# A change to a kernel

A Trainium2 kernel in Tile. Each change is traced through the code before it is run; then its result is given, and at the end why.

## The inputs

From the reference program:

~~~python
D_MODEL = 2048
BATCH = 1
SEQ = 256
DEPTH = 2
A_WIDTH = D_MODEL // 2
A_HEADS = 8
A_HEAD_DIM = A_WIDTH // A_HEADS
GMLP_CHUNK = 128
B_WIDTH = D_MODEL // 2
B_HEAD_DIM = 128
B_HEADS = B_WIDTH // B_HEAD_DIM
HGRN_CHUNK = 64
C_HEAD_DIM = 128
C_HEADS = D_MODEL // C_HEAD_DIM
ATTN_BLOCK = 128
FFN_HIDDEN = ((8 * D_MODEL // 3 + 255) // 256) * 256
CONV_WIDTH = 3
RMS_EPS = 1e-6
N_AB = (DEPTH + 1) // 2
N_C = DEPTH // 2
AB_IN = 2 * A_WIDTH + 4 * B_WIDTH
C_IN = 4 * D_MODEL + C_HEADS
kernel_name = "hybrid_gmlp_hgrn2_fox_convffn"
_drawn_inputs = setup_inputs
def setup_inputs(seed: int = 0) -> dict:
    key = jax.random.key(seed)
    ks = jax.random.split(key, 20)
    f32 = jnp.float32
    def dense(k, shape, fan_in):
        return jax.random.normal(k, shape, f32) * (fan_in ** -0.5)
    def gain(k, shape):
        return 1.0 + 0.02 * jax.random.normal(k, shape, f32)
    def small(k, shape, s=0.02):
        return s * jax.random.normal(k, shape, f32)
    return {
        "x": jax.random.normal(ks[0], (BATCH, SEQ, D_MODEL), f32),
        "mix_norm": gain(ks[1], (DEPTH, D_MODEL)),
        "ab_w_in": dense(ks[2], (N_AB, D_MODEL, AB_IN), D_MODEL),
        "ab_sp_w": dense(ks[3], (N_AB, A_HEADS, GMLP_CHUNK, GMLP_CHUNK), GMLP_CHUNK),
        "ab_sp_b": small(ks[4], (N_AB, A_HEADS, GMLP_CHUNK)),
        "ab_v_norm": gain(ks[5], (N_AB, A_WIDTH)),
        "hgrn_gamma": small(ks[6], (DEPTH + 1, B_WIDTH)),
        "hgrn_o_norm": gain(ks[7], (N_AB, B_HEAD_DIM)),
        "ab_w_out": dense(ks[8], (N_AB, A_WIDTH + B_WIDTH, D_MODEL), A_WIDTH + B_WIDTH),
        "c_w_in": dense(ks[9], (N_C, D_MODEL, C_IN), D_MODEL),
        "c_b_f": small(ks[10], (N_C, C_HEADS), 0.1),
        "c_q_norm": gain(ks[11], (N_C, C_HEAD_DIM)),
        "c_k_norm": gain(ks[12], (N_C, C_HEAD_DIM)),
        "c_w_out": dense(ks[13], (N_C, D_MODEL, D_MODEL), D_MODEL),
        "ffn_norm": gain(ks[14], (DEPTH, D_MODEL)),
        "ffn_w_up": dense(ks[15], (DEPTH, D_MODEL, 2 * FFN_HIDDEN), D_MODEL),
        "ffn_conv_w": dense(ks[16], (DEPTH, CONV_WIDTH, 2 * FFN_HIDDEN), CONV_WIDTH),
        "ffn_conv_b": small(ks[17], (DEPTH, 2 * FFN_HIDDEN)),
        "ffn_w_down": dense(ks[18], (DEPTH, FFN_HIDDEN, D_MODEL), FFN_HIDDEN),
    }
def setup_inputs(seed=0):
    import zlib
    import numpy as np
    out = dict(_drawn_inputs(seed))
    spreads = {}
    factors = {'ab_sp_b': 5.729,
     'ab_v_norm': 7.688,
     'hgrn_gamma': 8.0,
     'hgrn_o_norm': 5.718,
     'c_b_f': 5.06,
     'c_q_norm': 8.0,
     'c_k_norm': 8.0,
     'ffn_norm': 2.862,
     'ffn_conv_b': 3.042}
    for name, (base, spread) in spreads.items():
        noise = np.random.default_rng([zlib.crc32(name.encode()), seed]).standard_normal(out[name].shape)
        drawn = base * np.exp(spread * noise) if base else spread * noise
        out[name] = __import__('jax').numpy.asarray(drawn.astype(out[name].dtype))
    for name, factor in factors.items():
        out[name] = (out[name] * factor).astype(out[name].dtype)
    return out
~~~

## The kernel

This version passes the check below.

~~~python
from contextlib import ExitStack
import concourse.bass as bass
import concourse.tile as tile
from concourse import mybir
from concourse._compat import with_exitstack
F32 = mybir.dt.float32
F32R = mybir.dt.float32r
AF = mybir.ActivationFunctionType
ALU = mybir.AluOpType
AX = mybir.AxisListType
P = 128
S = 256
D = 2048
KT = D // P
NH = 8
CH = 16
HID = 5632
HT = HID // P
GRP = 11
EPS = 1e-6
LEVELS = (64, 32, 16, 8, 4, 2, 1)
NL = len(LEVELS)
MCOLS = (NL + 2) * P
C_MIX, C_FFN, C_GAM = 0, 32, 64
C_ON, C_VN, C_QN, C_KN, C_BF = 88, 89, 97, 98, 99
C_CW = 100
C_CB = C_CW + 2 * 3 * 2 * HT
NPP = C_CB + 2 * 2 * HT
K_ID, K_TRI, K_CM, K_MSK = 0, 128, 256, 384
NK = K_MSK + NL * 64
LNEXP = "natural_log_exp_and_others"
TABLE = {AF.Ln: LNEXP, AF.Exp: LNEXP, AF.Sigmoid: "sigmoid_and_others",
         AF.Gelu: "gelu_and_others", AF.Silu: "silu_and_others"}
@with_exitstack
def tile_trunk(ctx: ExitStack, tc: tile.TileContext, x, pp_d, cst_d, mlev_d,
               w_v, w_f, w_g, w_i, w_q, w_u, w_abo, w_cf, w_cqkv, w_cg, w_co, w_up, w_dn, spw_d, spb_d, out):
    nc = tc.nc
    V, SC, PE = nc.vector, nc.scalar, nc.tensor
    cp = ctx.enter_context(tc.tile_pool(name="cp", bufs=1))
    wp = ctx.enter_context(tc.tile_pool(name="wp", bufs=4))
    apool = ctx.enter_context(tc.tile_pool(name="ap", bufs=KT))
    tp = ctx.enter_context(tc.tile_pool(name="tp", bufs=2))
    pm = ctx.enter_context(tc.tile_pool(name="pm", bufs=3, space=bass.MemoryType.PSUM))
    px = ctx.enter_context(tc.tile_pool(name="px", bufs=1, space=bass.MemoryType.PSUM))
    count = [0]
    def nm(base):
        count[0] += 1
        return f"{base}_{count[0]}"
    xT = []
    xload = []
    for c0, n in ((0, 2), (2, 2), (4, 4), (8, 4), (12, 4)):
        t = cp.tile([P, n, S], F32, tag=f"x{c0}", name=f"x{c0}")
        xload.append((t, c0, n))
        xT += [t[:, i] for i in range(n)]
    pp = cp.tile([P, NPP], F32, tag="pp", name="pp")
    cst = cp.tile([P, NK], F32, tag="cst", name="cst")
    ones = cp.tile([P, P], F32, tag="ones", name="ones")
    eps = cp.tile([P, 1], F32, tag="eps", name="eps")
    one1 = cp.tile([P, 1], F32, tag="one1", name="one1")
    SC.dma_start(pp[:, 0:C_CW], pp_d[:, 0:C_CW])
    for t, c0, n in xload:
        SC.dma_start(t, x[:, c0:c0 + n, :])
    V.memset(ones, 1.0)
    V.memset(eps, EPS)
    V.memset(one1, 1.0)
    ident = cst[:, K_ID:K_ID + P]
    order = mybir.DependencyInfo(mybir.DependencyClass.NoSync, mybir.DependencyReason.DATA)
    epoch = {"set": None, "load": None, "ops": []}
    def act(out_, in_, func, **kw):
        name = TABLE.get(func)
        if name is not None and name != epoch["set"]:
            ld = SC.preload_act_table_set(name)
            for o in epoch["ops"]:
                tc.add_manual_dep(ld.ins, o.ins.name, order, reason="table order")
            epoch.update(set=name, load=ld, ops=[ld])
        r = SC.activation(out_, in_, func, **kw)
        if name is not None:
            tc.add_manual_dep(r.ins, epoch["load"].ins.name, order, reason="table order")
            epoch["ops"].append(r)
        return r
    def bank(tag="px"):
        n = nm(tag)
        return px.tile([P, 512], F32, tag=tag, name=n, bufs=banks[tag])
    banks = {"px": 5}
    flight, queue = [], []
    def tick():
        while queue and len(flight) < depth[0]:
            flight.append(queue.pop(0))
        for g in list(flight):
            if next(g, flight) is flight:
                flight.remove(g)
    depth = [2]
    def drain():
        while flight or queue:
            tick()
    def weights(src, n):
        w = wp.tile([P, n], F32, tag="w", name=nm("w"), bufs=4)
        nc.sync.dma_start(w, src)
        wh = wp.tile([P, n], F32R, tag="wh", name=nm("wh"), bufs=3)
        SC.activation(wh, w, AF.Copy)
        wl = wp.tile([P, n], F32R, tag="wl", name=nm("wl"), bufs=3)
        V.tensor_tensor(wl, w, wh.bitcast(F32), ALU.subtract)
        return wh, wl
    def project(wsrc, acts, chunks=(8, 8), k0=0):
        ps = pm.tile([P, 512], F32, tag="pm", name=nm("pm"))
        nk = sum(chunks)
        done = 0
        for c in chunks:
            lo = (k0 + done) * P
            tick()
            wh, wl = weights(wsrc[:, lo:lo + c * P], c * P)
            for k in range(c):
                a = acts[done + k]
                first, last = done + k == 0, done + k == nk - 1
                PE.matmul(ps, wh[:, k * P:(k + 1) * P], a,
                          start=first, stop=False, skip_group_check=True)
                PE.matmul(ps[:, S:2 * S], wl[:, k * P:(k + 1) * P], a[:, 0:S],
                          start=False, stop=last, skip_group_check=True)
            done += c
        return ps
    def project_tok(wsrc, norm, feed=False):
        ps = [pm.tile([P, 512], F32, tag="pm", name=nm("pm")) for _ in range(2)]
        k = 0
        for c in ((1, 1) + (2,) * 7 if feed else (2,) * 8):
            if feed:
                for i in range(c):
                    norm.feed_split(k + i)
            tick()
            wh, wl = weights(wsrc[:, k * 512:(k + c) * 512], c * 512)
            for T in range(2):
                for i in range(c):
                    a = norm.a[k + i]
                    ah, al = a[:, T * P:(T + 1) * P], a[:, S + T * P:S + (T + 1) * P]
                    h, l = (t[:, i * 512:(i + 1) * 512] for t in (wh, wl))
                    PE.matmul(ps[T], ah, h, start=k + i == 0, stop=False)
                    PE.matmul(ps[T], ah, l, start=False, stop=False)
                    PE.matmul(ps[T], al, h, start=False, stop=k + i == KT - 1)
            if feed:
                for i in range(c):
                    norm.feed_square(k + i)
            k += c
        return ps
    def fold(ps):
        t = tp.tile([P, S], F32, tag="ev", name=nm("ev"), bufs=3)
        SC.activation(t, ps[:, S:2 * S], AF.Copy)
        V.tensor_tensor(t, ps[:, 0:S], t, ALU.add)
        return t
    def project_norm(wsrc, acts, R, out=None):
        t = fold(project(wsrc, acts))
        if out is None:
            out = t
        V.tensor_tensor(out, t, R, ALU.mult)
        return out
    def split(dst, src, gain=None):
        if gain is None:
            SC.activation(dst[:, 0:S], src, AF.Copy)
            V.tensor_tensor(dst[:, S:2 * S], src, dst[:, 0:S].bitcast(F32), ALU.subtract)
        else:
            SC.activation(dst[:, 0:S], src, AF.Copy, scale=gain)
            V.scalar_tensor_tensor(dst[:, S:2 * S], src, gain, dst[:, 0:S].bitcast(F32),
                                   ALU.mult, ALU.subtract)
    def rsq(dst, src, n):
        tag = "sq" if dst.shape[-1] == S else f"rm{len(dst.shape)}{dst.shape[-1]}"
        m = tp.tile(list(dst.shape), F32, tag=tag, name=nm("rm"))
        t = tp.tile(list(dst.shape), F32, tag=tag, name=nm("rt"))
        V.tensor_scalar(m, src, 1.0 / n, EPS, ALU.mult, ALU.add)
        act(dst, m, AF.Ln)
        act(dst, dst, AF.Exp, scale=-0.5)
        V.scalar_tensor_tensor(t, dst, -0.5, dst, ALU.mult, ALU.mult)
        V.tensor_tensor(t, t, m, ALU.mult)
        V.scalar_tensor_tensor(dst, t, 1.5, dst, ALU.add, ALU.mult)
    def sumsq(dst, src, sq):
        V.tensor_tensor(sq, src, src, ALU.mult)
        V.tensor_reduce(dst, sq.rearrange("p (h d) -> p h d", d=P), AX.X, ALU.add)
    class Norm:
        def __init__(self, col):
            self.col = col
            self.a = [None] * KT
            self.acc = cp.tile([P, S], F32, tag="acc", name=nm("acc"), bufs=2)
            self.n = 0
        def feed_split(self, k):
            a = apool.tile([P, 512], F32R, tag="a", name=nm("a"), bufs=KT)
            split(a, xT[k], pp[:, self.col + k:self.col + k + 1])
            self.a[k] = a
        def feed_square(self, k):
            if self.n == 0:
                SC.activation(self.acc, xT[k], AF.Square)
            else:
                sq = tp.tile([P, S], F32, tag="sq", name=nm("sq"))
                SC.activation(sq, xT[k], AF.Square)
                V.tensor_tensor(self.acc, self.acc, sq, ALU.add)
            self.n += 1
        def feed(self, k):
            self.feed_split(k)
            self.feed_square(k)
        def finish(self, tok=False):
            ps = bank()
            PE.matmul(ps[:, 0:S], ones, self.acc, start=True, stop=True)
            R = cp.tile([P, S], F32, tag="R", name=nm("R"), bufs=2)
            rsq(R, ps[:, 0:S], D)
            if not tok:
                return R
            p2 = bank()
            for T in range(2):
                PE.matmul(p2[:, 2 * T:2 * T + 2], self.acc[:, T * P:(T + 1) * P], ones[:, 0:2],
                          start=True, stop=True)
            Rt = cp.tile([P, 2], F32, tag="Rt", name=nm("Rt"), bufs=2)
            rsq(Rt, p2[:, 0:4].rearrange("p (t two) -> p t two", two=2)[:, :, 0], D)
            return R, Rt
    def add_x(m, ps):
        t = tp.tile([P, S], F32, tag="ev", name=nm("ev"), bufs=3)
        SC.activation(t, ps[:, S:2 * S], AF.Copy)
        V.tensor_tensor(xT[m], xT[m], ps[:, 0:S], ALU.add)
        V.tensor_tensor(xT[m], xT[m], t, ALU.add)
    def mixer_ab(norm):
        es = ExitStack()
        hp = es.enter_context(tc.tile_pool(name="hp", bufs=1))
        def quad(n):
            return hp.tile([P, 512], F32R, tag="two", name=nm(n), bufs=2 * NH + 1)
        def keep(n):
            return hp.tile([P, S], F32, tag="keep", name=nm(n), bufs=3 * NH)
        gv = []
        for g in range(2):
            ps = project_tok(w_v[g], norm, feed=g == 0)
            if g == 0:
                R, Rt = norm.finish(tok=True)
            v = hp.tile([P, 2, 512], F32, tag="tok", name=nm("gv"), bufs=2)
            for T in range(2):
                act(v[:, T], ps[T], AF.Gelu, scale=Rt[:, T:T + 1])
            gv.append(v)
        A = norm.a
        SC.dma_start(cst, cst_d)
        wt = hp.tile([P, 2, NH, P], F32, tag="QK", name="wt", bufs=2)
        SC.dma_start(wt[:, 0], spw_d)
        SC.dma_start(wt[:, 1], spb_d.partition_broadcast(P))
        M = hp.tile([P, MCOLS], F32R, tag="M", name="M")
        mst = hp.tile([P, MCOLS], F32, tag="QK", name="mst", bufs=2)
        SC.dma_start(mst, mlev_d)
        SC.dma_start(pp[:, C_CW:NPP], pp_d[:, C_CW:NPP])
        V.tensor_copy(M, mst)
        V.tensor_tensor(wt[:, 0], wt[:, 0], cst[:, K_TRI:K_TRI + P].unsqueeze(1)
                        .to_broadcast([P, NH, P]), ALU.mult)
        ss = hp.tile([P, 4 * NH], F32, tag="ss", name="ss")
        for g in range(2):
            for T in range(2):
                i = (2 * g + T) * 4
                j = hp.tile([P, 512], F32, tag="smk", name=nm("junk"), bufs=1)
                sumsq(ss[:, i:i + 4], gv[g][:, T], j)
        rsq(ss[:, 0:2 * NH], ss[:, 0:2 * NH], P)
        for g in range(2):
            for T in range(2):
                i = (2 * g + T) * 4
                v4 = gv[g][:, T].rearrange("p (h d) -> p h d", d=P)
                V.tensor_tensor(v4, v4, ss[:, i:i + 4].unsqueeze(2).to_broadcast([P, 4, P]), ALU.mult)
        mg = []
        for h in range(NH):
            ps = bank()
            for c in range(2):
                d0 = (h % 4) * P
                PE.matmul(ps[:, c * P:(c + 1) * P], gv[h // 4][:, c, d0:d0 + P], wt[:, 0, h],
                          start=True, stop=True)
            m = keep("mg")
            V.scalar_tensor_tensor(m.rearrange("p (c t) -> p c t", c=2),
                                   ps[:, 0:S].rearrange("p (c t) -> p c t", c=2),
                                   pp[:, C_VN + h:C_VN + h + 1],
                                   wt[:, 1, h].unsqueeze(1).to_broadcast([P, 2, P]),
                                   ALU.mult, ALU.add)
            mg.append(m)
        gam = pp[:, C_GAM:C_GAM + 3 * NH]
        gm = hp.tile([P, 4 * NH], F32, tag="gm", name="gm")
        mx, sm_, lb, omlb = (gm[:, i * NH:(i + 1) * NH] for i in range(4))
        ge = hp.tile([P, 3 * NH], F32, tag="ge", name="ge")
        g3 = [gam[:, i * NH:(i + 1) * NH] for i in range(3)]
        e3 = [ge[:, i * NH:(i + 1) * NH] for i in range(3)]
        V.tensor_tensor(mx, g3[0], g3[1], ALU.max)
        V.tensor_tensor(mx, mx, g3[2], ALU.max)
        for i in range(3):
            V.tensor_tensor(e3[i], g3[i], mx, ALU.subtract)
        act(ge, ge, AF.Exp)
        V.tensor_tensor(omlb, e3[1], e3[2], ALU.add)
        V.tensor_tensor(sm_, omlb, e3[0], ALU.add)
        V.reciprocal(sm_, sm_)
        V.tensor_tensor(omlb, omlb, sm_, ALU.mult)
        V.tensor_tensor(lb, e3[0], sm_, ALU.mult)
        V.tensor_scalar(lb, lb, 2.0 ** -63, None, ALU.max)
        lf, kq, sg = [], [], []
        for h in range(NH):
            z = project_norm(w_f[h], A, R)
            l = keep("lf")
            t = hp.tile([P, 2, S], F32, tag="two", name=nm("kq"), bufs=2 * NH + 1)
            act(l, z, AF.Sigmoid)
            act(t[:, 0], z, AF.Sigmoid, scale=-1.0)
            V.tensor_scalar(t[:, 0], t[:, 0], omlb[:, h:h + 1], None, ALU.mult)
            lf.append(l)
            kq.append(t)
        for h in range(NH):
            act(lf[h], lf[h], AF.Ln, bias=lb[:, h:h + 1], scale=omlb[:, h:h + 1])
        yB = [None] * KT
        def hgrn(h, itok):
            l, t = lf[h], kq[h]
            d0 = (h % 4) * P
            ps = bank()
            for T in range(2):
                PE.transpose(ps[:, T * P:(T + 1) * P], l[:, T * P:(T + 1) * P], ident)
            lh = hp.tile([P, S], F32R, tag="lh", name=nm("lh"), bufs=1)
            ll = hp.tile([P, S], F32R, tag="ll", name=nm("ll"), bufs=1)
            SC.activation(lh, ps[:, 0:S], AF.Copy)
            V.tensor_tensor(ll, ps[:, 0:S], lh.bitcast(F32), ALU.subtract)
            yield
            E = hp.tile([P, 8, S], F32, tag="QK", name=nm("E"), bufs=2)
            st = hp.tile([P, 2, P], F32, tag="st", name=nm("st"), bufs=2)
            for T in range(2):
                tt = slice(T * P, (T + 1) * P)
                for b in range(2):
                    mo = T * P + b * 512
                    dps = bank("pd")
                    PE.matmul(dps, lh[:, tt], M[:, mo:mo + 512], start=True, stop=False)
                    PE.matmul(dps, ll[:, tt], M[:, mo:mo + 512], start=False, stop=True)
                    d3 = dps.rearrange("p (l t) -> p l t", t=P)
                    l0 = T + 4 * b
                    n = min(4, 8 - l0)
                    act(E[:, l0:l0 + n, tt], d3[:, 0:n], AF.Exp)
                    if n < 4:
                        act(E[:, 0, tt], d3[:, 3], AF.Exp)
                if T == 0:
                    dg = bank()
                    for T2 in range(2):
                        t2 = slice(T2 * P, (T2 + 1) * P)
                        PE.matmul(dg[:, t2], t[:, 0, t2], t[:, 1, t2], start=True, stop=True)
                    V.tensor_tensor(st, dg[:, 0:S].rearrange("p (a b) -> p a b", a=2),
                                    ident.unsqueeze(1).to_broadcast([P, 2, P]), ALU.mult)
                    yield
            for li, n in enumerate((P,) + LEVELS):
                ev = E[:, li].rearrange("p (b two n) -> p b two n", two=2, n=n)
                src = t.rearrange("p a s -> p (a s)")
                src = bass.AP(src.tensor, src.offset, [list(src.ap[0]), [2 * n, P // n],
                                                       [S + n, 2], [1, n]])
                V.tensor_tensor(ev, ev, src, ALU.mult)
            yield
            yield
            smk = hp.tile([P, NL * P], F32, tag="smk", name=nm("smk"), bufs=1)
            stv = st.rearrange("p a b -> p (a b)")
            for c0, c1 in ((0, 4), (4, NL)):
                sps = bank()
                for li in range(c0, c1):
                    n = LEVELS[li]
                    for T in range(2):
                        tt = slice(T * P, (T + 1) * P)
                        qv = E[:, 1 + li, tt].rearrange("p (b two n) -> p b two n",
                                                        two=2, n=n)[:, :, 1, :]
                        o0 = (li - c0) * P + T * 64
                        PE.matmul(sps[:, o0:o0 + 64], E[:, 1 + li, tt], qv, start=True, stop=True)
                if c0 == 0:
                    xps = bank()
                    PE.matmul(xps[:, 0:P], E[:, 0, 0:P], E[:, 0, P:S], start=True, stop=True)
                    s128 = hp.tile([P, P], F32, tag="s128", name=nm("s128"), bufs=2)
                    SC.activation(s128, xps[:, 0:P], AF.Copy)
                w = (c1 - c0) * P
                msk = cst[:, K_MSK + c0 * 64:K_MSK + c1 * 64].rearrange("p (l t) -> p l t", t=64)
                V.tensor_tensor(
                    smk[:, c0 * P:c1 * P].rearrange("p (l a t) -> p l a t", a=2, t=64),
                    sps[:, 0:w].rearrange("p (l a t) -> p l a t", a=2, t=64),
                    msk.unsqueeze(2).to_broadcast([P, c1 - c0, 2, 64]), ALU.mult)
                for li in range(c0, c1):
                    n = LEVELS[li]
                    sv = stv.rearrange("p (b two n) -> p b two n", two=2, n=n)[:, :, 1, :]
                    V.tensor_tensor(sv, sv, smk[:, li * P:(li + 1) * P].rearrange(
                        "p (b n) -> p b n", n=n), ALU.add)
            yield
            yield
            op = bank()
            i0, i1 = (itok[:, T, d0:d0 + P] for T in range(2))
            PE.matmul(op[:, 0:P], st[:, 0], i0, start=True, stop=True)
            PE.matmul(op[:, P:S], s128, i0, start=True, stop=False)
            PE.matmul(op[:, P:S], st[:, 1], i1, start=False, stop=True)
            so = hp.tile([P, 2], F32, tag="so", name=nm("so"), bufs=2)
            ot = hp.tile([P, 2, P], F32, tag="ot", name=nm("ot"), bufs=2)
            for T in range(2):
                SC.activation(ot[:, T], op[:, T * P:(T + 1) * P], AF.Square,
                              accum_out=so[:, T:T + 1])
            rsq(so, so, P)
            for T in range(2):
                SC.activation(ot[:, T], op[:, T * P:(T + 1) * P], AF.Copy, scale=so[:, T:T + 1])
            yield
            tps = bank()
            for T in range(2):
                PE.transpose(tps[:, T * P:(T + 1) * P], ot[:, T], ident)
            SC.activation(l, tps[:, 0:S], AF.Copy, scale=pp[:, C_ON:C_ON + 1])
        for h in range(NH):
            if h % 4 == 0:
                ps = project_tok(w_i[h // 4], norm)
                itok = hp.tile([P, 2, 512], F32, tag="tok", name=nm("itok"), bufs=2)
                for T in range(2):
                    SC.activation(itok[:, T], ps[T], AF.Copy, scale=Rt[:, T:T + 1])
            project_norm(w_q[h], A, R, kq[h][:, 1])
            queue.append(hgrn(h, itok))
            sg.append(project_norm(w_g[h], A, R, keep("sg")))
        todo = []
        for h in range(NH):
            z = hp.tile([P, S], F32, tag="zu", name=nm("zu"), bufs=6)
            project_norm(w_u[h], A, R, z)
            todo.append((h, z))
            if h == NH - 1:
                drain()
            if queue or flight:
                continue
            if sg:
                sig = []
                for b in range(NH):
                    s = hp.tile([P, S], F32, tag="zu", name=nm("sig"), bufs=6)
                    act(s, sg[b], AF.Sigmoid)
                    V.tensor_tensor(s, s, sg[b], ALU.mult)
                    V.tensor_tensor(s, s, lf[b], ALU.mult)
                    yB[8 + b] = quad("yb")
                    split(yB[8 + b], s)
                sg = []
            for b, z in todo:
                act(z, z, AF.Gelu)
                V.tensor_tensor(z, z, mg[b], ALU.mult)
                yB[b] = quad("ya")
                split(yB[b], z)
            todo = []
        nxt = Norm(C_FFN)
        ks = [yB[8 + h] for h in range(NH)] + [yB[h] for h in range(NH)]
        for m in range(KT):
            add_x(m, project(w_abo[m], ks))
            nxt.feed(m)
        es.close()
        return nxt
    def mixer_c(norm):
        es = ExitStack()
        hp = es.enter_context(tc.tile_pool(name="cpool", bufs=1))
        dp = es.enter_context(tc.tile_pool(name="dp", bufs=1, space=bass.MemoryType.DRAM))
        A = norm.a
        R, Rt = norm.finish(tok=True)
        yB = []
        os_ = [hp.tile([P, 2, S], F32, tag="two", name=nm("oc"), bufs=CH + 1)
               for _ in range(CH // 2)]
        gq = hp.tile([P, 1], F32, tag="gq", name="gq")
        V.tensor_scalar(gq, pp[:, C_QN:C_QN + 1], float(P) ** -0.5, None, ALU.mult)
        f = project_norm(w_cf, A, R, hp.tile([P, S], F32, tag="f", name="f"))
        fa = hp.tile([P, S], F32, tag="fa", name="fa")
        fc = hp.tile([P, S], F32, tag="fc", name="fc")
        on = hp.tile([P, S], F32, tag="on", name="on")
        V.memset(on, 1.0)
        V.tensor_scalar(f, f, pp[:, C_BF:C_BF + 1], None, ALU.add)
        SC.activation(fa, f, AF.Abs)
        act(fa, fa, AF.Exp, scale=-1.0)
        act(fa, fa, AF.Ln, bias=one1)
        V.scalar_tensor_tensor(f, f, 0.0, fa, ALU.min, ALU.subtract)
        V.tensor_tensor_scan(fc, on, f, 0.0, ALU.mult, ALU.add)
        cd = dp.tile([CH, S], F32, tag="cd", name="cd")
        nc.sync.dma_start(cd, fc[0:CH, :])
        ct = hp.tile([P, 2, CH], F32, tag="ct", name="ct")
        for T in range(2):
            ps = bank()
            PE.transpose(ps[:, 0:P], fc[:, T * P:(T + 1) * P], ident)
            V.tensor_copy(ct[:, T], ps[:, 0:CH])
        cb = hp.tile([P, CH, S], F32, tag="cb", name="cb")
        nc.sync.dma_start(cb, cd.partition_broadcast(P))
        def attend(h, q, k, v):
            d0 = (h % 4) * P
            tps = bank()
            for j, t in enumerate((q, k)):
                for T in range(2):
                    PE.transpose(tps[:, (2 * j + T) * P:(2 * j + T + 1) * P], t[:, T, d0:d0 + P], ident)
            qk = hp.tile([P, 2, S], F32, tag="qk", name=nm("qk"), bufs=2)
            for j, g in enumerate((gq, pp[:, C_KN:C_KN + 1])):
                SC.activation(qk[:, j], tps[:, j * S:(j + 1) * S], AF.Copy, scale=g)
            yield
            sp = bank()
            PE.matmul(sp[:, 0:P], qk[:, 0, 0:P], qk[:, 1, 0:P], start=True, stop=True)
            PE.matmul(sp[:, P:3 * P], qk[:, 0, P:S], qk[:, 1], start=True, stop=True)
            sc = hp.tile([P, 3, P], F32, tag="sc", name=nm("sc"), bufs=3)
            scf = sc.rearrange("p a b -> p (a b)")
            V.scalar_tensor_tensor(scf[:, 0:P], sp[:, 0:P], ct[:, 0, h:h + 1], cb[:, h, 0:P],
                                   ALU.add, ALU.subtract)
            V.scalar_tensor_tensor(scf[:, P:3 * P], sp[:, P:3 * P], ct[:, 1, h:h + 1], cb[:, h],
                                   ALU.add, ALU.subtract)
            V.tensor_tensor(sc[:, 0::2], sc[:, 0::2], cst[:, K_CM:K_CM + P].unsqueeze(1)
                            .to_broadcast([P, 2, P]), ALU.add)
            mxs = hp.tile([P, 2], F32, tag="mxs", name=nm("mxs"), bufs=2)
            sms = hp.tile([P, 2], F32, tag="sms", name=nm("sms"), bufs=2)
            parts = ((0, P), (P, 3 * P))
            for T, (a, b) in enumerate(parts):
                V.tensor_reduce(mxs[:, T:T + 1], scf[:, a:b], AX.X, ALU.max, negate=True)
            for T, (a, b) in enumerate(parts):
                act(scf[:, a:b], scf[:, a:b], AF.Exp, bias=mxs[:, T:T + 1],
                    accum_out=sms[:, T:T + 1])
            V.reciprocal(sms, sms)
            for T, (a, b) in enumerate(parts):
                V.tensor_scalar(scf[:, a:b], scf[:, a:b], sms[:, T:T + 1], None, ALU.mult)
            yield
            yield
            pps = bank()
            for b in range(3):
                PE.transpose(pps[:, b * P:(b + 1) * P], sc[:, b], ident)
            pt = hp.tile([P, 3 * P], F32, tag="pt", name=nm("pt"), bufs=2)
            SC.activation(pt, pps[:, 0:3 * P], AF.Copy)
            yield
            op = bank()
            PE.matmul(op[:, 0:S], v[:, 0, d0:d0 + P], pt[:, 0:S], start=True, stop=False)
            PE.matmul(op[:, P:S], v[:, 1, d0:d0 + P], pt[:, S:3 * P], start=False, stop=True)
            V.tensor_copy(os_[h // 2][:, h % 2], op[:, 0:S])
        for g in range(CH // 4):
            qkv = []
            ss = hp.tile([P, 2, 2, 4], F32, tag="ss", name=nm("ss"), bufs=2)
            for j in range(3):
                ps = project_tok(w_cqkv[j * (CH // 4) + g], norm)
                z = hp.tile([P, 2, 512], F32, tag=f"z{j}", name=nm("z"), bufs=2)
                for T in range(2):
                    SC.activation(z[:, T], ps[T], AF.Copy, scale=Rt[:, T:T + 1])
                    if j < 2:
                        s = hp.tile([P, 512], F32, tag="junk", name=nm("junk"), bufs=1)
                        sumsq(ss[:, j, T], z[:, T], s)
                if j < 2:
                    rsq(ss[:, j], ss[:, j], P)
                    for T in range(2):
                        z4 = z[:, T].rearrange("p (h d) -> p h d", d=P)
                        V.tensor_tensor(z4, z4, ss[:, j, T].unsqueeze(2).to_broadcast([P, 4, P]),
                                        ALU.mult)
                qkv.append(z)
            queue.extend(attend(h, *qkv) for h in range(4 * g, 4 * g + 4))
        todo = []
        for h in range(CH):
            z = hp.tile([P, S], F32, tag="zg", name=nm("zg"), bufs=6)
            project_norm(w_cg[h], A, R, z)
            todo.append((h, z))
            if queue or flight:
                continue
            for b, z in todo:
                act(z, z, AF.Sigmoid)
                V.tensor_tensor(z, z, os_[b // 2][:, b % 2], ALU.mult)
                yB.append(hp.tile([P, 512], F32R, tag="two", name=nm("yc"), bufs=CH + 1))
                split(yB[b], z)
            todo = []
        nxt = Norm(C_FFN + KT)
        for m in range(KT):
            add_x(m, project(w_co[m], yB))
            nxt.feed(m)
        es.close()
        return nxt
    def ffn(l, norm, last):
        es = ExitStack()
        hp = es.enter_context(tc.tile_pool(name="fp", bufs=1))
        A = norm.a
        R = norm.finish()
        nxt = None if last else Norm(C_MIX + KT)
        def conv(j):
            z = project_norm(w_up[l, j], A, R)
            def w(i):
                c = C_CW + (l * 3 + i) * 2 * HT + j
                return pp[:, c:c + 1]
            cb = C_CB + l * 2 * HT + j
            c = hp.tile([P, S], F32, tag="conv", name=nm("conv"), bufs=4)
            SC.activation(c, z, AF.Identity, bias=pp[:, cb:cb + 1], scale=w(2))
            V.scalar_tensor_tensor(c[:, 1:], z[:, :S - 1], w(1), c[:, 1:], ALU.mult, ALU.add)
            V.scalar_tensor_tensor(c[:, 2:], z[:, :S - 2], w(0), c[:, 2:], ALU.mult, ALU.add)
            return c
        def up(g):
            hid = []
            for i in range(GRP):
                j = g * GRP + i
                a = conv(j)
                b = conv(HT + j)
                act(a, a, AF.Silu)
                V.tensor_tensor(a, a, b, ALU.mult)
                t = hp.tile([P, 512], F32R, tag="hid", name=nm("hid"), bufs=2 * GRP)
                split(t, a)
                hid.append(t)
            return hid
        def down(g, hid):
            for m in range(KT):
                add_x(m, project(w_dn[l, m], hid, chunks=(6, 5), k0=g * GRP))
                if g == HT // GRP - 1:
                    if last:
                        nc.sync.dma_start(out[:, m, :], xT[m])
                    else:
                        nxt.feed(m)
        hids = [up(0)]
        for g in range(HT // GRP):
            if g + 1 < HT // GRP:
                hids.append(up(g + 1))
            down(g, hids[g])
        es.close()
        return nxt
    banks.update(px=3, pd=2)
    norm = mixer_ab(Norm(C_MIX))
    norm = ffn(0, norm, False)
    norm = mixer_c(norm)
    ffn(1, norm, True)
def _constants(np):
    r = np.arange(P)
    cst = np.zeros((P, NK), np.float32)
    cst[:, K_ID:K_ID + P] = np.eye(P)
    cst[:, K_TRI:K_TRI + P] = (r[:, None] <= r[None, :])
    cst[:, K_CM:K_CM + P] = np.where(r[None, :] > r[:, None], -1e30, 0.0)
    mlev = np.zeros((P, NL + 2, P), np.float32)
    mlev[:, 0] = r[:, None] > r[None, :]
    mlev[:, NL + 1] = r[:, None] <= r[None, :]
    j = np.arange(64)
    for i, n in enumerate(LEVELS):
        t = (j // n) * 2 * n + n + j % n
        cst[:, K_MSK + i * 64:K_MSK + (i + 1) * 64] = (
            (r[:, None] // (2 * n) == t[None, :] // (2 * n)) & (r[:, None] % (2 * n) < n))
        mid = (r // (2 * n)) * 2 * n + n - 1
        mlev[:, 1 + i] = (((r[:, None] > mid[None, :]) & (r[:, None] <= r[None, :])) |
                          ((r[:, None] > r[None, :]) & (r[:, None] <= mid[None, :])))
    return cst, mlev.reshape(P, MCOLS)
def kernel(**inputs):
    import numpy as np
    import concourse.bacc as _bacc
    import concourse.tile as _tile
    from concourse.bass_utils import run_bass_kernel_spmd as _run
    a = {k: np.asarray(v) for k, v in inputs.items()}
    def cols(v):
        return np.ascontiguousarray(v.reshape(-1, P).T)
    def blocks(w, n=P):
        k, m = w.shape
        return np.ascontiguousarray(
            w.reshape(k // P, P, m // n, n).transpose(2, 1, 0, 3)).reshape(m // n, P, k // P * n)
    bf = np.zeros((P, 1), np.float32)
    bf[:CH, 0] = a["c_b_f"][0]
    pp = np.concatenate([
        cols(a["mix_norm"]), cols(a["ffn_norm"]), cols(a["hgrn_gamma"]), cols(a["hgrn_o_norm"]),
        cols(a["ab_v_norm"]), cols(a["c_q_norm"]), cols(a["c_k_norm"]), bf,
        cols(a["ffn_conv_w"]), cols(a["ffn_conv_b"])], axis=1)
    assert pp.shape == (P, NPP)
    cst, mlev = _constants(np)
    def ab(part):
        c = "uvqfig".index(part) * (D // 2)
        return a["ab_w_in"][0][:, c:c + D // 2]
    wc = a["c_w_in"][0]
    wf = np.concatenate([wc[:, 4 * D:], np.zeros((D, P - CH), np.float32)], axis=1)
    arrays = {
        "x": a["x"][0].reshape(S, KT, P).transpose(2, 1, 0),
        "pp": pp, "cst": cst, "mlev": mlev,
        "w_v": blocks(ab("v"), 512), "w_f": blocks(ab("f")), "w_g": blocks(ab("g")),
        "w_i": blocks(ab("i"), 512), "w_q": blocks(ab("q")), "w_u": blocks(ab("u")),
        "w_abo": blocks(np.concatenate(
            [a["ab_w_out"][0][D // 2:], a["ab_w_out"][0][:D // 2]], axis=0)),
        "w_cf": blocks(wf)[0], "w_cqkv": blocks(wc[:, :3 * D], 512), "w_cg": blocks(wc[:, 3 * D:4 * D]),
        "w_co": blocks(a["c_w_out"][0]),
        "w_up": np.stack([blocks(w) for w in a["ffn_w_up"]]),
        "w_dn": np.stack([blocks(w) for w in a["ffn_w_down"]]),
        "spw": a["ab_sp_w"][0].transpose(2, 0, 1),
        "spb": a["ab_sp_b"][0],
    }
    nc = _bacc.Bacc("TRN2", target_bir_lowering=False, num_devices=1)
    feed, args = {}, []
    for name, v in arrays.items():
        v = np.ascontiguousarray(v)
        feed[f"in_{name}"] = v
        args.append(nc.dram_tensor(f"in_{name}", v.shape, F32, kind="ExternalInput").ap())
    args.append(nc.dram_tensor("out", (P, KT, S), F32, kind="ExternalOutput").ap())
    with _tile.TileContext(nc) as tc:
        tile_trunk(tc, *args)
    r = _run(nc, [feed], core_ids=[0])
    return np.ascontiguousarray(r.results[0]["out"].transpose(2, 1, 0)).reshape(1, S, D)
~~~

## The check

Each version is built for the chip and then run in the instruction-level simulator with its race detector on. The run must end, and the outputs must be finite and agree with the reference within bounds. A version can fail by a data race, a semaphore race, a deadlock, NaN or inf, wrong values, a read of memory that it has not written, or a refusal by the build. The simulator fills memory that was never written with NaN and refuses most reads of bytes that still belong to an earlier tile. Tile gives a tile its slot at its first write; tiles of one tag take their slots in the order in which the code first writes them, while other ready work may be reordered; a deadlock over slots is found when the kernel is built.

## Change 1, to the kernel above

~~~diff
--- before.py
+++ after.py
@@ -18,6 +18,7 @@
 HT = HID // P
 GRP = 11
 EPS = 1e-6
+WARM = 12
 LEVELS = (64, 32, 16, 8, 4, 2, 1)
 NL = len(LEVELS)
 MCOLS = (NL + 2) * P
@@ -55,13 +56,9 @@
     pp = cp.tile([P, NPP], F32, tag="pp", name="pp")
     cst = cp.tile([P, NK], F32, tag="cst", name="cst")
     ones = cp.tile([P, P], F32, tag="ones", name="ones")
-    eps = cp.tile([P, 1], F32, tag="eps", name="eps")
     one1 = cp.tile([P, 1], F32, tag="one1", name="one1")
-    SC.dma_start(pp[:, 0:C_CW], pp_d[:, 0:C_CW])
-    for t, c0, n in xload:
-        SC.dma_start(t, x[:, c0:c0 + n, :])
+    nc.gpsimd.dma_start(pp[:, 0:C_CW], pp_d[:, 0:C_CW])
     V.memset(ones, 1.0)
-    V.memset(eps, EPS)
     V.memset(one1, 1.0)
     ident = cst[:, K_ID:K_ID + P]
     order = mybir.DependencyInfo(mybir.DependencyClass.NoSync, mybir.DependencyReason.DATA)
@@ -90,6 +87,12 @@
             if next(g, flight) is flight:
                 flight.remove(g)
     depth = [2]
+    SC.preload_act_table_set(LNEXP)
+    for i, (t, c0, n) in enumerate(xload):
+        (SC if i else nc.sync).dma_start(t, x[:, c0:c0 + n, :])
+    warm = pm.tile([P, 512], F32, tag="pm", name="warm")
+    for i in range(WARM):
+        PE.matmul(warm[:, 0:P], ones, ones, start=True, stop=True)
     def drain():
         while flight or queue:
             tick()
@@ -137,7 +140,7 @@
                     PE.matmul(ps[T], al, h, start=False, stop=k + i == KT - 1)
             if feed:
                 for i in range(c):
-                    norm.feed_square(k + i)
+                    norm.feed_square(k + i, nc.gpsimd)
             k += c
         return ps
     def fold(ps):
@@ -182,13 +185,13 @@
             a = apool.tile([P, 512], F32R, tag="a", name=nm("a"), bufs=KT)
             split(a, xT[k], pp[:, self.col + k:self.col + k + 1])
             self.a[k] = a
-        def feed_square(self, k):
+        def feed_square(self, k, eng=None):
             if self.n == 0:
                 SC.activation(self.acc, xT[k], AF.Square)
             else:
                 sq = tp.tile([P, S], F32, tag="sq", name=nm("sq"))
                 SC.activation(sq, xT[k], AF.Square)
-                V.tensor_tensor(self.acc, self.acc, sq, ALU.add)
+                (eng or V).tensor_tensor(self.acc, self.acc, sq, ALU.add)
             self.n += 1
         def feed(self, k):
             self.feed_split(k)
@@ -382,6 +385,7 @@
             for T in range(2):
                 SC.activation(ot[:, T], op[:, T * P:(T + 1) * P], AF.Copy, scale=so[:, T:T + 1])
             yield
+            yield
             tps = bank()
             for T in range(2):
                 PE.transpose(tps[:, T * P:(T + 1) * P], ot[:, T], ident)
@@ -395,6 +399,12 @@
             project_norm(w_q[h], A, R, kq[h][:, 1])
             queue.append(hgrn(h, itok))
             sg.append(project_norm(w_g[h], A, R, keep("sg")))
+        def gated(b, s, z):
+            V.tensor_tensor(s, s, z, ALU.mult)
+            V.tensor_tensor(s, s, lf[b], ALU.mult)
+            yB[8 + b] = quad("yb")
+            split(yB[8 + b], s)
+            yield
         todo = []
         for h in range(NH):
             z = hp.tile([P, S], F32, tag="zu", name=nm("zu"), bufs=6)
@@ -402,17 +412,15 @@
             todo.append((h, z))
             if h == NH - 1:
                 drain()
-            if queue or flight:
+            if sg and (queue or flight):
                 continue
             if sg:
-                sig = []
+                sigs = []
                 for b in range(NH):
-                    s = hp.tile([P, S], F32, tag="zu", name=nm("sig"), bufs=6)
+                    s = keep("sig")
                     act(s, sg[b], AF.Sigmoid)
-                    V.tensor_tensor(s, s, sg[b], ALU.mult)
-                    V.tensor_tensor(s, s, lf[b], ALU.mult)
-                    yB[8 + b] = quad("yb")
-                    split(yB[8 + b], s)
+                    sigs.append(s)
+                queue.extend(gated(b, sigs[b], sg[b]) for b in range(NH))
                 sg = []
             for b, z in todo:
                 act(z, z, AF.Gelu)
@@ -420,6 +428,7 @@
                 yB[b] = quad("ya")
                 split(yB[b], z)
             todo = []
+        drain()
         nxt = Norm(C_FFN)
         ks = [yB[8 + h] for h in range(NH)] + [yB[h] for h in range(NH)]
         for m in range(KT):
~~~

### Trace

1. The hunks in order.
   - `WARM = 12` is a new constant.
   - The `eps` tile and its memset go. The first `pp` load moves to the `nc.gpsimd` queue, and the x loads move down.
   - A bare `SC.preload_act_table_set(LNEXP)` is added, with x loads on sync (i = 0) and ACT (the rest). Twelve matmuls write a `pm`-tagged tile `warm`.
   - `feed_square(k + i, nc.gpsimd)` puts the `acc` addition of the feed path on GpSimd.
   - `hgrn` gains a `yield` before the last transposes.
   - A generator `gated` takes over the multiply and split for `yB[8 + b]`.
   - The condition becomes `if sg and (queue or flight)`. The sigmoid outputs move from tag `zu` (6 slots) to `keep` (`bufs=3 * NH`), and the products are queued.
   - A `drain()` precedes `nxt = Norm(C_FFN)`.

2. Does anything still read `eps`? `rsq` uses the Python constant `EPS` as an immediate, and the `Ln` biases are `lb` and `one1`. No reader is left, so the removal is harmless.

3. Loads. `pp[:, 0:C_CW]` comes from gpsimd, while `pp[:, C_CW:NPP]` still comes from ACT; the columns are disjoint and neither load casts, so both are plain. The x loads are traced before `mixer_ab(Norm(C_MIX))`, so `split(a, xT[k], ...)` reads bytes already traced as written. Tile supplies the waits. `tick` and `drain` do not touch x. This closes.

4. The warm matmuls. `PE.matmul(warm[:, 0:P], ones, ones, start=True, stop=True)` reads `ones`, which `V.memset(ones, 1.0)` filled above. The output is 128 fp32 columns, 512 bytes of one 2 KiB bank. All twelve are TensorE writes from one row tile, which stay in program order. Nothing reads `warm`; its slot is one of the three of `pm`. `project_tok` then takes the other two, and later tiles take warm's bank after its release. They begin with `start=True`, which the Trainium skill's page on PSUM gives as clearing the bits of the bank. Banks: pm 3 + px 3 + pd 2 = 8. This closes.

5. The bare table preload. `epoch["set"]` stays None, so the first `act` (Gelu in `mixer_ab`) issues its own load. The uncovered functions before it are Copy and Square, which use no tracked table. Could the scheduler move the bare preload past the Gelu load? It has no manual edge, but also no operand to wait for, and it is first on ACT in code. The printed lines do not settle more than that, and a ready instruction of earliest priority has no reason to fall behind. A possible concern only.

6. GpSimd `tensor_tensor(self.acc, self.acc, sq, ALU.add)`: all operands are fp32 SBUF tiles, not PSUM, so the engine may take them. At k = 0 `acc` is written by ACT; for k = 1 to 15 GpSimd updates it. Each Q7 core reads its own 16 partitions, which it wrote itself, so the skill's warning about another core's partitions does not apply. `finish` reads `acc` on TensorE under Tile's semaphore. This closes.

7. How long does `hgrn` live, and when is the gate block first entered? Yields: 1 after `ll`, 1 in `T == 0`, 2, 2, and now 2 at the end, so 8 yields and 9 calls of `next`. Counting ticks from the append of head 0, with 2 ticks per `project` and 8 per `project_tok`, heads arrive at 0, 4, 8, 12, 24, 28, 32, 36. With depth 2 they run over ticks 1–9, 5–13, 10–18, 14–22, 25–33, 29–37, 34–42, 38–46. The `w_g[7]` projection uses 37 and 38; `w_u[0..3]` use 39–46. After `w_u[3]`, tick 46 exhausts head 7. So the block is entered at h = 3 with four z tiles in `todo`, within the 6 slots of `zu`.

8. Slots of `keep` at that entry. The tag has 3 · 8 = 24 slots. First writes so far: eight `mg` (spatial gate), eight `lf`, eight `sg`, which makes 24. `sig` tiles 25 to 32 are now wanted: `s = keep("sig")`, first written by `act(s, sg[b], AF.Sigmoid)`. Which of the 24 can be free by then?
   - `mg[b]` is last read by `V.tensor_tensor(z, z, mg[b], ALU.mult)`, which is traced after the sigmoids and follows `act(z, z, AF.Gelu)`.
   - `lf[b]` is last read in `gated`: `V.tensor_tensor(s, s, lf[b], ALU.mult)`, which needs `s`.
   - `sg[b]` is read by the sigmoid and again in `gated`: `V.tensor_tensor(s, s, z, ALU.mult)`, which needs `s`.
   `sg = []` only drops Python references; the release waits for all accessors.

9. Can the reordering of other ready work break this? The mg reads could in principle run before the sigmoids, since they read z and mg only. But Gelu and Sigmoid are in different sets. In `act`, the switch runs `ld = SC.preload_act_table_set(name)` and, for every op of the epoch, `tc.add_manual_dep(ld.ins, o.ins.name, order, ...)`; the Gelu then depends on that load. At h = 3 the epoch before it is the sigmoid epoch holding all eight sigmoids. So Gelu 0 waits for the gelu load, the load waits for sigmoids 0 to 7, and sigmoid 0 waits for a `keep` slot. Such a slot comes from mg (behind Gelu), or from lf or sg (behind `s` of some head, whose sigmoid has no slot). The circle is closed for the very first sig tile, before any is written.

10. Was any mg freed earlier? With `sg` non-empty and queue or flight non-empty, h = 0, 1, 2 hit `continue`, so no mg multiply precedes. No other code reads mg, and `hgrn` writes its result into the existing `lf` tile rather than a new one. If the tick count of step 7 were off by some trips, the order inside the block stays sigmoids first, then Gelu, so the finding does not depend on it. In the old code sig tiles used `zu`, whose slots were freed by the product and split before the next, so no `keep` slot was sought.

11. Remaining places. Tag `two` has 17 slots: eight kq tiles finish with `hgrn`, then 8 yb and 8 ya, 16, fit. `gated` is a generator with a `yield`, so `next` works; h = 7 drains, and the extra `drain()` leaves all `yB` set before `ks`. Since `sg` is empty after h = 3, later z tiles proceed at once. These close.

12. Weighing. The slot cycle of steps 8 and 9 is certain on every schedule and is met while the kernel is being built, ahead of any simulated value. The bare preload of step 5 is only a possibility and comes later. The forecast is a deadlock over the `keep` slots: 24 live tiles, a 25th wanted by the first `sig`, and every release behind that sigmoid.

Verdict before the run: it deadlocks (chance of passing: 4 in 100).

### Result

The version deadlocked.

~~~text
DeadlockException: Deadlock detected!
Tile sig_594_3073 (needed by I-3075, InstActivation from kernel.py::73) is waiting for a slot of tag 'keep' of pool 'hp' (bufs=24); all of that tag's slots are held by lf_128_670, lf_138_725, lf_148_779, lf_158_833, lf_168_887, lf_178_941, lf_188_995, lf_198_1049, mg_105_570, mg_107_575, mg_109_580, mg_111_585, mg_113_590, mg_115_595, mg_117_600, mg_119_605, sg_235_1261, sg_262_1398, sg_299_1583, sg_337_1772, sg_414_2166, sg_441_2303, sg_478_2488, sg_516_2677.
Tile zu_630_3241 (needed by I-3300, InstTensorTensor from kernel.py::155) is waiting for a slot of tag 'zu' of pool 'hp' (bufs=6); all of that tag's slots are held by zu_534_2768, zu_555_2867, zu_570_2951, zu_584_3019, zu_606_3111, zu_618_3176.
Tile wh_669_3450 (needed by I-3451, InstActivation from kernel.py::103) is waiting for a slot of tag 'wh' of pool 'wp' (bufs=3); all of that tag's slots are held by wh_657_3375, wh_660_3397, wh_666_3428.
Tile w_688_3558 (needed by I-3559, InstDMACopy from kernel.py::101) is waiting for a slot of tag 'w' of pool 'wp' (bufs=4); all of that tag's slots are held by w_668_3448, w_675_3481, w_678_3503, w_685_3536.
If the tiles on a line above must be live at the same time, raise bufs= for their tag or give some of them another tag.
  line 665, in kernel: with _tile.TileContext(nc) as tc:
~~~

## Trying a fix

Steps 8 and 9 found this: `sig_594_3073`, wanted by I-3075, is the 25th `keep` tile, and the message's holders are eight `lf`, eight `mg` and eight `sg`. The repair can give the sigmoids storage outside `keep`; `kq[b]` is already dead there and costs no space.

~~~diff
--- before.py
+++ after.py
@@ -418,5 +418,5 @@
                 sigs = []
                 for b in range(NH):
-                    s = keep("sig")
+                    s = kq[b][:, 0]
                     act(s, sg[b], AF.Sigmoid)
                     sigs.append(s)
~~~

Every `hgrn` has finished when the block is entered, so `kq[b][:, 0]` is free to overwrite and no `keep` slot is sought. The new risk is tag `two`: each `kq[b]` now lives until its split. Unreleased `kq` plus `yb` tiles never exceed nine, and `ya` adds at most eight, so 17 slots suffice. The six `zu` slots only hold z tiles. Left over are the bare preload and the GpSimd addition, both judged small. Chance of passing: 88 in 100.

The patched version passed the check.

The pass confirms that the slot cycle is gone with the sigmoids in `kq[b][:, 0]`; the patched version was not run on a chip. The patch cures the fault for the check and keeps the queued products. It gives up the earlier release of each `kq` slot, which now waits for that head's `split`. A tag of their own with eight slots would break the cycle too, but it needs 8 KiB more per partition. By the printed tile sizes the pools open in `mixer_ab` already take about 207.6 KiB (`cp` 27, `wp` 40, `ap` 32, `tp` 5, `hp` 103, rounded), and the Trainium skill's page on SBUF gives about 208 KiB as usable, so it would not fit without savings elsewhere.

## Why change 1 failed

A slot comes free only after every access to its tile, so where all slots of a tag are held, a new tile's first write deadlocks if every holder's release waits on that same write, by data or through ordering edges. That comes from Tile's rules; the edge between Gelu and the sigmoids comes from `tc.add_manual_dep` in `act`. Before the change the sigmoid outputs took `zu` slots, each released after its own `split`, whatever `mg`, `lf` and `sg` still held.

On a chip. The build stops while the instructions are being ordered, so no program exists and nothing reaches a chip.

The trace in hindsight. The forecast was right and its cause is the real one; steps 8 and 9 decided it.

Step 7 recounts correctly: nine calls of `next` per head, and the last head finished at tick 46, the second tick of `w_u[3]`. The numbers that `nm` puts into the names bear out the entry trip: `sig_594` lies between the fourth `zu` tile, `zu_584`, and the fifth, `zu_606`. Step 10 rightly makes the finding independent of it.

Step 5 is false in one point: the first `act` is not the Gelu but the `Ln` in `rsq`, which `norm.finish(tok=True)` calls before the Gelu is traced. Its load is of `LNEXP`, the same set as the bare preload, and the Gelu load comes after it. The rest of step 5 rested on a guess about how the bare preload is scheduled, and the verdict does not depend on it. Step 6 is also too broad in saying that each Q7 core wrote what it reads: ScalarE writes every `sq` and the first `acc`, and Tile's semaphores order those reads, so its conclusion stands. The patched version still has that preload, and its pass shows no harm in the check. That pass also includes the warm matmuls, the moved loads and the GpSimd addition, though no run tested one of them alone.

To carry over. When a change moves a temporary to another tag, count that tag's live tiles at the first write of the new one. If they fill the tag, check whether every holder's release waits on that same write, including through manual ordering edges such as the activation-table epochs.
